# A change to a kernel

A Trainium2 kernel in raw Bass. Each change is traced through the code before it is run; then its result is given, and at the end why.

## The inputs

From the reference program:

~~~python
D_MODEL = 1024
BATCH = 1
SEQ = 2048
DEPTH = 1
CHUNK = 64
Q_BLOCK = 128
EPS = 1e-6
NEG_INF = -1e30
ATT_HEADS = 8
ATT_KV_HEADS = 2
ATT_HEAD_DIM = 64
ATT_Q_WIDTH = ATT_HEADS * ATT_HEAD_DIM
ATT_KV_WIDTH = ATT_KV_HEADS * ATT_HEAD_DIM
IDX_HEADS = 8
IDX_DIM = 32
TOPK_MAX = 256
ROPE_THETA = 500000.0
ROPE_FRACTION = 4
MLSTM_HEADS = 4
MLSTM_HEAD_DIM = 128
MLSTM_WIDTH = MLSTM_HEADS * MLSTM_HEAD_DIM
CONV_WIDTH = 4
N_GROUPS = 4
EXPERTS_PER_GROUP = 8
N_EXPERTS = N_GROUPS * EXPERTS_PER_GROUP
TOP_K_EXPERTS = 2
D_EXPERT = 512
MOE_BLOCK = 128
SPLIT_SIZES = (ATT_Q_WIDTH, ATT_KV_WIDTH, ATT_KV_WIDTH,
               IDX_HEADS * IDX_DIM, IDX_DIM, IDX_HEADS,
               MLSTM_WIDTH, MLSTM_WIDTH, MLSTM_WIDTH, MLSTM_WIDTH,
               MLSTM_HEADS, MLSTM_HEADS,
               D_MODEL, D_MODEL)
D_IN_PROJ = sum(SPLIT_SIZES)
kernel_name = 'hybrid_dsa_mlstm_hmoe_block'
~~~

The reference program's inputs, by name, type and shape:

~~~text
x: float32 [1, 2048, 1024]
positions: int32 [1, 2048]
g_norm_mix: float32 [1, 1024]
w_in: float32 [1, 1024, 5168]
g_q_att: float32 [1, 64]
g_k_att: float32 [1, 64]
w_conv_mlstm: float32 [1, 4, 1024]
b_conv_mlstm: float32 [1, 1024]
b_igate: float32 [1, 4]
b_fgate: float32 [1, 4]
g_norm_mlstm_out: float32 [1, 512]
w_proj_att: float32 [1, 512, 1024]
w_proj_mlstm: float32 [1, 512, 1024]
w_out: float32 [1, 1024, 1024]
g_norm_moe: float32 [1, 1024]
w_router_group: float32 [1, 1024, 4]
b_router_group: float32 [1, 4]
w_router_expert: float32 [1, 1024, 32]
b_router_expert: float32 [1, 32]
w_exp_gate: float32 [1, 32, 1024, 512]
w_exp_up: float32 [1, 32, 1024, 512]
w_exp_down: float32 [1, 32, 512, 1024]
~~~

## The kernel

This version passes the check below. Parts that the changes do not touch are left out, as marked.

~~~python
import math
from contextlib import ExitStack
import concourse.bass as bass
from concourse import mybir
import numpy as np
F32 = mybir.dt.float32
F32R = mybir.dt.float32r
BF16 = mybir.dt.bfloat16
I32 = mybir.dt.int32
U32 = mybir.dt.uint32
ALU = mybir.AluOpType
ACT = mybir.ActivationFunctionType
AX = mybir.AxisListType
P = 128
SEQ, DM = 2048, 1024
# ... lines 16 to 21 left out
AH, AKV, AD = 8, 2, 64
# ... lines 23 to 25 left out
MH, MD = 4, 128
# ... lines 27 to 43 left out
        self.eng, self.sem, self.done, self.at, self.k = eng, sem, 0, 0, 0
# ... lines 45 to 70 left out
        def sem(name):
            held.append(nc.alloc_semaphore(prefix + name))
            if name in first:
                nc.gpsimd.sem_inc(held[-1], START)
            return held[-1]
# ... lines 76 to 107 left out
def merge_and_output(pg, LG, BI, shared):
# ... lines 109 to 115 left out
    with ExitStack() as c:
        sb = lambda n, s, d=F32: c.enter_context(nc.sbuf_tensor("o_" + n, s, d))
        sem = pg.semaphores(c, "o_")
# ... lines 119 to 125 left out
        X, XT, SQ = sb("x", [P, 2, DM]), sb("xT", [P, KT, P]), sb("sq", [P, DM], BF16)
# ... lines 127 to 152 left out
        def _(sp):
# ... lines 154 to 177 left out
            def residual(t):
# ... lines 179 to 182 left out
                sp.dma_start(X[:, t % 2, :], i["x"][t * P:(t + 1) * P, :]).then_inc(x_in[t % 2], 16)
# ... lines 184 to 218 left out
        def _(pool):
# ... lines 220 to 225 left out
            for t in range(NT):
                rows, b = slice(t * P, (t + 1) * P), t % 2
                pool.wait_ge(x1_ok, t + 1)
                pool.dma_start(x1_d[rows, :], X[:, b, :]).then_inc(st1[b], 16)
# ... lines 230 to 235 left out
        def _(act):
# ... lines 237 to 266 left out
            def squares(t):
# ... lines 268 to 273 left out
                nc.scalar.activation(SQ[:, :], X[:, b, :], ACT.Square, accum_out=ss[:, b:b + 1]).then_inc(sq_ok, 1)
# ... lines 275 to 302 left out
        def _(dve):
# ... lines 304 to 345 left out
            def output(t):
# ... lines 347 to 349 left out
                v.scalar_tensor_tensor(out=X[:, b, :], in0=po[:, :], scalar=0.5, in1=X[:, b, :], op0=ALU.mult, op1=ALU.add).then_inc(x1_ok, 1)
# ... lines 351 to 355 left out
                v.scalar_tensor_tensor(out=XN[:, b, :], in0=X[:, b, :], scalar=rs[:, b:b + 1], in1=G[:, :],
# ... lines 357 to 391 left out
        def _(pe):
# ... lines 393 to 403 left out
            def transposes(t, z):
# ... lines 405 to 408 left out
                for k in range(4):
                    last = nc.tensor.transpose(pt[:, k, :], X[:, t % 2, (4 * z + k) * P:(4 * z + k + 1) * P], IDN[:, :])
# ... lines 411 to 450 left out
def route_and_experts(pg, LG, BI, shared):
# ... lines 452 to 455 left out
    with ExitStack() as c:
        sb = lambda n, s, d=F32: c.enter_context(nc.sbuf_tensor("e_" + n, s, d))
        sem = pg.semaphores(c, "e_", "y_ps ya_ok yv_ok")
# ... lines 459 to 463 left out
        TO, TOF, to, pad = sb("to", [P, NBLK], I32), sb("to_f", [P, NBLK]), sb("to_now", [P, 3], I32), sb("pad", [P, 1])
# ... lines 465 to 469 left out
        BE = sb("be", [1, LAST + 1], I32)
# ... lines 471 to 492 left out
        nb, be, bs, le, ef = sb("nb", [P, NE]), sb("blocks_end", [P, NE]), sb("bs", [P, 1, NE]), sb("le", [P, NE]), sb("ef", [P, 1])
# ... lines 494 to 520 left out
        def _(sp):
            def load_gate_up(e, cond, last=None):
                for u in range(KT):
                    if last is not None:
# ... lines 525 to 528 left out
            def load_down(e, cond, last=None):
                for k in range(KH):
                    if last is not None:
# ... lines 532 to 716 left out
        def _(act):
            act.wait_ge(ex_in, 1)
            nc.scalar.activation(ge, ge, ACT.Exp).then_inc(ex_ok, 1)
            act.wait_ge(ex_in, 2)
            nc.scalar.activation(xp[:, :, :], df[:, :, :], ACT.Exp).then_inc(ex_ok, 1)
# ... lines 722 to 733 left out
            def gate_up_weights(n, lo, hi, first=False):
                for u in range(lo, hi):
# ... lines 736 to 777 left out
        def _(dve):
# ... lines 779 to 789 left out
            def first_max(x, m, hot, pri, w):
                n = x.shape[2]
                s(v.tensor_reduce(m[:, :, 0], x, AX.X, ALU.max))
                s(v.tensor_tensor(pri, x, m.broadcast_to([P, NT, n]), ALU.is_equal))
                s(v.tensor_tensor(pri, pri, w.broadcast_to([P, NT, n]), ALU.mult))
                s(v.tensor_reduce(mt[:, :, 0], pri, AX.X, ALU.max))
# ... lines 796 to 800 left out
            s(v.tensor_reduce(il, sel.rearrange("p t g e -> p t e g"), AX.X, ALU.add))
# ... lines 802 to 806 left out
            s(v.tensor_reduce(gs[:, :, 0], ge, AX.X, ALU.add))
# ... lines 808 to 835 left out
            s(v.tensor_reduce(SLf[:, :, 0], T2.rearrange("p k t e -> p (k t) e"), AX.X, ALU.add))
# ... lines 837 to 871 left out
            def gate_up_weights(n, lo, hi):
                for u in range(lo, hi):
# ... lines 874 to 936 left out
def project_head(pg, h_hi, h_lo, w_raw, w_hi, w_lo):
    nc, i = pg.nc, pg.i
    proj = pg.dram("projT", (CT * P, SEQ))
    qh_d, kh_d = pg.dram("q_parts", (2, AH * AD, SEQ)), pg.dram("k_parts", (2, AKV * AD, SEQ))
# ... lines 941 to 944 left out
        sem = pg.semaphores(c)
        w_v = i["w_in"].rearrange("(k p) n -> p k n", p=P)
        head_operands(pg, c, sem, h_hi, h_lo, w_v, w_raw, w_hi, w_lo)
def head_operands(pg, c, sem, h_hi, h_lo, w_v, w_raw, w_hi, w_lo):
# ... lines 949 to 951 left out
    X, T1, T2, SQ = sb("x", [P, 3, 512]), sb("t1", [P, 2, 512]), sb("t2", [P, 512]), sb("sq", [P, 3, 512])
    HI, LO = sb("hi", [P, 2, 512], F32R), sb("lo", [P, 2, 512], F32R)
# ... lines 954 to 970 left out
    XT = 8
# ... lines 972 to 989 left out
    def _(sp):
        def load(m):
            tile = ORDER[m] if m < HEAD else m
            sp.wait_ge(wl_ok, m)
            sp.dma_start(w_raw[:, :, :], w_v[:, :, tile * P:(tile + 1) * P]).then_inc(w_in, 16)
        def store(u):
# ... lines 996 to 1002 left out
            for s, part in enumerate((HI, LO)):
# ... lines 1004 to 1007 left out
                elif tile == 4:
                    out = pg.d["k_parts"][s, :, cols(q)]
# ... lines 1010 to 1029 left out
        load(1)
        for t in range(XT, NT):
            tokens(t)
        for u in range(HUNITS + 3):
            if IDX <= u < KEY or PLAIN <= u < HUNITS:
                tile = ORDER[u // NCH]
                sp.wait_ge(x_ok, u + 1)
                sp.dma_start(proj[tile * P:(tile + 1) * P, cols(u % NCH)], X[:, u % 3, :]).then_inc(x_st[u % NCH], 16)
            if 3 <= u < PLAIN + 3:
                store(u - 3)
            if u % NCH == 2 and u // NCH + 2 < HEAD + READY:
                load(u // NCH + 2)
# ... lines 1042 to 1051 left out
    def _(pool):
# ... lines 1053 to 1068 left out
        for u in range(ROPED):
# ... lines 1070 to 1073 left out
            nc.gpsimd.tensor_tensor(T1[:, u % 2, :], X[:, u % 3, :], TAB[:, angle_table(u), cols(u % NCH)], ALU.mult).then_inc(t1_ok, 1)
    @block.tensor
    def _(pe):
# ... lines 1077 to 1107 left out
        def prepare(u):
# ... lines 1109 to 1111 left out
            if u < ROPED:
                if u >= 2:
                    pe.wait_ge(t2_ok, u - 1)
                nc.tensor.matmul(rot[:, u % 2, :], (turn_i if u < KEY else turn_a)[:, :], X[:, u % 3, :], start=True, stop=True).then_inc(rot_ok, 1)
# ... lines 1116 to 1118 left out
            elif u >= IDX:
                for t in range(4):
                    last = nc.tensor.transpose(aux[:, u % 2, t * P:(t + 1) * P], X[:, u % 3, t * P:(t + 1) * P], ident[:, :])
# ... lines 1122 to 1139 left out
    def _(act):
# ... lines 1141 to 1145 left out
        def take(u):
# ... lines 1147 to 1156 left out
            if KEY <= u < ROPED:
                g = 1 if u < KEY + NCH else 0
                nc.scalar.activation(X[:, u % 3, :], ps[:, u % 4, :], ACT.Identity, scale=gains[:, g:g + 1]).then_inc(x_ok, 1)
# ... lines 1160 to 1162 left out
            else:
                nc.scalar.copy(X[:, u % 3, :], ps[:, u % 4, :]).then_inc(x_ok, 1)
# ... lines 1165 to 1333 left out
SCORE_STEPS = [(n, h, lo, hi) for quad in QUADS for _, n in quad for h in range(IH) for lo, hi in pieces(n)]
AT_ONCE = 2 * KT
class Pace:
# ... lines 1337 to 1348 left out
    def total(self):
        for quad in QUADS:
            for _, n in quad:
                for h in range(IH):
                    for lo, hi in pieces(n):
                        self.score(hi - lo, h)
# ... lines 1355 to 1362 left out
def tail_and_index(pg, h_hi, h_lo, w_raw, w_hi, w_lo):
# ... lines 1364 to 1366 left out
    with ExitStack() as c:
        sb = lambda n, s, d=F32: c.enter_context(nc.sbuf_tensor("x_" + n, s, d))
        sem = pg.semaphores(c, "x_")
# ... lines 1370 to 1396 left out
        def _(sp):
            def load(m):
                at, w = cols(m)
                if m > READY:
                    sp.wait_ge(wl_ok, m - READY)
                sp.dma_start(w_raw[:, :, 0:w], w_v[:, :, at:at + w]).then_inc(w_in, 16)
# ... lines 1403 to 1409 left out
            for m in range(TAIL):
                store(NCH * m)
                store(NCH * m + 1)
                if m + 2 < TAIL:
                    load(m + 2)
# ... lines 1415 to 1419 left out
        def _(pool):
            def load(x):
                if x >= 2:
                    pool.wait_ge(z_ok, sum(IH * len(pieces(n)) for n in BLOCKS[:x - 1]))
                src = pg.d["iq_parts"].rearrange("s (h d) n -> s d h n", d=ID)
                for k in range(4):
                    pool.dma_start(IQ[k * ID:(k + 1) * ID, x % 2, :, :].bitcast(F32), src[k // 2, :, :, BLOCKS[x] * P:(BLOCKS[x] + 1) * P]
                                   ).then_inc(iq_in[x % 2], 16)
# ... lines 1428 to 1431 left out
            load(0)
            load(1)
            nc.gpsimd.memset(neg[:, :], NEG)
            nc.gpsimd.memset(onei[:, :], 1)
            for z in (cnt, need, thr):
                nc.gpsimd.memset(z[:, :], 1.0 if z is thr else 0.0)
# ... lines 1438 to 1441 left out
            for g, quad in enumerate(QUADS):
                for k in range(len(quad)):
                    if x + k + 2 < len(BLOCKS):
                        load(x + k + 2)
# ... lines 1446 to 1451 left out
        def _(pe):
# ... lines 1453 to 1472 left out
            def z(k):
                n, h, lo, hi = SCORE_STEPS[k]
                x = BLOCKS.index(n)
                if h == 0 and lo == 0:
# ... lines 1477 to 1479 left out
                for a in range(lo, hi, 512):
                    e = min(hi, a + 512)
                    last = nc.tensor.matmul(zp[:, k % 2, a - lo:e - lo], IQ[:, x % 2, h, :], IK[:, a:e], start=True, stop=True)
# ... lines 1483 to 1490 left out
            for quad in QUADS:
                for _, n in quad:
                    for h in range(IH):
                        for lo, hi in pieces(n):
                            pace.score(hi - lo, h)
# ... lines 1496 to 1509 left out
        def _(act):
# ... lines 1511 to 1530 left out
            def relu(k):
                n, h, lo, hi = SCORE_STEPS[k]
# ... lines 1533 to 1535 left out
                nc.scalar.activation(R[:, k % 2, 0:hi - lo], zp[:, k % 2, 0:hi - lo], ACT.Relu).then_inc(relu_ok, 1)
# ... lines 1537 to 1539 left out
            for g, quad in enumerate(QUADS):
                mine = [(j, n) for j, n in quad if j >= 2]
                act.wait_ge(m_ok, x)
                for _, n in quad:
                    for h in range(IH):
                        for lo, hi in pieces(n):
                            relu(k)
                            k += 1
                            pace.score(hi - lo, h)
# ... lines 1549 to 1575 left out
        def _(dve):
# ... lines 1577 to 1594 left out
            for g, quad in enumerate(QUADS):
                for j, n in quad:
# ... lines 1597 to 1599 left out
                    for h in range(IH):
                        for lo, hi in pieces(n):
                            acc, r = S[:, j, lo:hi], R[:, k % 2, 0:hi - lo]
# ... lines 1603 to 1610 left out
                            pace.score(hi - lo, h)
# ... lines 1612 to 1685 left out
def attend_and_recur(pg, shared):
# ... lines 1687 to 1689 left out
    sum_d, rec_d = pg.dram("exp_sums", (AH, SEQ)), pg.dram("inverse_sums", (AH, SEQ))
    NGRP = SEQ // 512
    RW = MH * NT
    m_d, wi_d, dec_d = pg.dram("m_neg_rows", (RW, P)), pg.dram("inter_rows", (RW, P)), pg.dram("decay_rows", (1, RW))
    end_d, car_d = pg.dram("chunk_ends", (RW, 2)), pg.dram("chunk_carry", (RW, 2))
    R4, E1, HALO = AH // AKV, MD + 1, CONV - 1
    KS_SCALE = MD ** -0.5
    AHEAD, RING = 4, 6
    STEPS = [(n, v) for n in range(NT) for v in range(AKV)]
    FIRST = [sum(n + 1 for n, _ in STEPS[:s]) for s in range(len(STEPS) + 1)]
    FLAT = FIRST[-1]
    at_nm, at_st, at = {0: 0}, {}, 1
    for s, (n, v) in enumerate(STEPS):
        for j in range(n + 1):
            at_st[s, j], at = at, at + 1
            if j == 0 and s + 1 < len(STEPS):
                at_nm[s + 1], at = at, at + 1
    def parts(n):
        return [(a, min(width(n), a + 512)) for a in range(0, width(n), 512)]
    LOG = [R4 * len(parts(n)) for n, _ in STEPS]
# ... lines 1710 to 1716 stand in the diff
    def unit_at(f, off):
        return UNITS_AT.index(f - off) if f - off in UNITS_AT else None
    LAG = 4
    V_AT = (3, 28, 60)
    SPLIT_AT = (8, 40, 80)
    def sums(d, g):
        return d[:, g * 512:(g + 1) * 512].rearrange("h (a b) -> h a b", b=32)
    def ended(f, off):
        return FIRST.index(f - off) - 1 if f - off in FIRST[1:] else None
    with ExitStack() as c:
        sb = lambda n, s, d=F32: c.enter_context(nc.sbuf_tensor("t_" + n, s, d))
        sem = pg.semaphores(c, "t_")
        idb, mxp = sb("ident_b", [P, P], BF16), sb("max_part", [P, 2, R4, 4])
        KS, K2 = sb("k", [P, AKV, SEQ], F32R), sb("k_shift", [P, AKV, SEQ], F32R)
        Q, Q2 = sb("q", [P, 4, AH, P], F32R), sb("q_shift", [P, 4, AH, P], F32R)
        MB = shared[:, 0:4096].bitcast(BF16).rearrange("p (s n) -> p s n", s=4)
        X, MN, WI = sb("m_X", [P, 2, 4, MH, P]), sb("m_MN", [P, 2, MH, P]), sb("m_WI", [P, 2, MH, P])
        units = [shared[:, lo:lo + n * w].rearrange("p (b w) -> p b w", b=n) for lo, n, w in ((4096, 3, 512), (5632, 2, 512), (6656, 3, HALO + 512))]
        CY, YM, GN = units[0], sb("m_Y", [P, 2, MH, P]), sb("m_gain", [P, MH, MD])
        OU, DEC = sb("out", [AD + 1, 2, R4, P]), sb("m_DEC", [P, MH, NT])
# ... lines 1737 to 1740 left out
        idf = sb("ident", [P, P])
        junk = sb("junk", [P, 2, 512], BF16)
        nmx = sb("neg_max", [P, RING, R4])
        PT = sb("probT", [P, 4, 512])
# ... lines 1745 to 1747 left out
        B2 = c.enter_context(nc.psum_tensor("t_B2", [P, 2, 512], F32))
        sum_in, rec_ok, rec_st = sem("sum_in"), sem("rec_ok"), sem("rec_st")
        gF, gI, ge, gl, gb, gd, gc, gM = (sb("g_" + n, [RW, P]) for n in ("F", "I", "e", "l", "b", "d", "cm", "M"))
        gW = sb("g_W", [RW, 4, P])
        bi, bf, one = (sb("g_" + n, [RW, 1]) for n in ("bi", "bf", "one"))
        ends, car, gx, gdec = sb("g_ends", [RW, 2]), sb("g_car", [RW, 2]), sb("g_x", [RW, 1]), sb("g_dec", [RW, 1])
        E4, C4, C2 = sb("g_E4", [MH, NT, 2]), sb("g_C4", [MH, NT + 1]), sb("g_C2", [MH, NT, 2])
        COL = sb("g_cols", [P, 4, MH, NT])
        U, TH = units[2], units[1]
        wt, bt = sb("v_w", [P, CONV, 2 * MH]), sb("v_b", [P, 2 * MH])
        CAUS = sb("m_caus", [P, P])
        QW, AR, MP, KW, T1, T2 = (sb("m_" + n, [P, MH, P]) for n in ("QW", "AR", "PT", "KW", "T1", "T2"))
        SQ = T2
        VO, CN, N1 = (sb("m_" + n, [P, MH, E1]) for n in ("VO", "CN", "N1"))
        den, rec, ss, ms, rs, sc = (sb("m_" + n, [P, MH]) for n in ("den", "rec", "ss", "ms", "rs", "sc"))
        inv = sb("m_powers", [P, 2, MH])
        SUM = sb("sums", [P, NGRP - 1, 32])
        hv = lambda z: z.rearrange("p (a b) n -> p a b n", b=2)
        wide = B2[:, :, :].rearrange("p a (b n) -> p a b n", b=2)[:, :, :, 0:E1]
        setup, idf_ok, idb_ok, row_ok = (sem(n) for n in ("setup", "idf_ok", "idb_ok", "row_ok"))
        k_in = [sem(f"k_in{q}") for q in range(NKC)]
# ... lines 1769 to 1774 stand in the diff
            "mask_set", "l_ok", "mx_ok", "nm_ok", "d_ok", "st_ok", "p_ok", "p_hi_ok", "p_lo_ok", "pv_ok", "out_ok", "v_hi_ok", "v_lo_ok"))
        g_w, g_ex, g_tr, g_ev, g_dma, own_s = (sem("g_" + n) for n in ("w", "ex", "tr", "ev", "dma", "own"))
        ss_ok, sc_ok, own_g = sem("m_ss_ok"), sem("m_scale_ok"), sem("own_g")
        g_in, c_in, taps = pg.sw_sem("t_g_in"), pg.sw_sem("t_u_in"), sem("u_taps_ok")
        u_in = [sem(f"u_in{b}") for b in range(3)]
        c_st = [sem(f"u_stored{b}") for b in range(3)]
        pad, y0_ok, tap_ok, th_ok, cy_ok = (sem("u_" + n) for n in ("pad", "y0_ok", "tap_ok", "th_ok", "out_ok"))
        x_in = [sem(f"m_x_in{b}") for b in range(2)]
        r_in = [sem(f"m_rows_in{b}") for b in range(2)]
        ym_st = [sem(f"m_stored{b}") for b in range(2)]
        (m_in, m_set, qw_ok, ar_ok, e_ok, s_ps, mp_ok, kw_ok, v_ps, vo_ok, n_ps, n1_ok, sq_ok, cs_ok, u_ps, cn_ok, t1_ok, h_ok, yt_ps, ym_ok) = (
            sem("m_" + n) for n in ("in", "set", "qw_ok", "ar_ok", "e_ok", "s_ps", "pt_ok", "kw_ok", "v_ps", "v_ok", "n_ps", "n1_ok", "sq_ok",
                                    "scaled_ok", "u_ps", "cn_ok", "t1_ok", "h_ok", "y_ps", "ym_ok"))
        block = c.enter_context(nc.Block())
        def queries(n):
            return pg.d["q_parts"].rearrange("s (h d) n -> s d h n", d=AD)[:, :, :, n * P:(n + 1) * P]
        def mask_loads(n):
            return 16 * (n // 4 if n % 4 < 2 else n // 4 + 1)
        def units_before(b, j):
            return len([k for k in range(j) if k % 3 == b])
        @block.sync
        def _(sp):
            def load(n):
                src = queries(n)
                for k in range(2):
                    sp.dma_start(Q[k * AD:(k + 1) * AD, n % 4, :, :].bitcast(F32), src[0]).then_inc(q_in[n % 4], 16)
                sp.dma_start(Q2[0:AD, n % 4, :, :].bitcast(F32), src[1]).then_inc(q2_in[n % 4], 16)
                if n >= 2:
                    sp.dma_start(MB[:, n % 4, 0:width(n)], pg.d["mask"][n][:, 0:width(n)]).then_inc(mk_in[n % 4], 16)
            def load_unit(j):
# ... lines 1805 to 1807 left out
                lo = max(0, q * 512 - HALO)
                sp.dma_start(U[:, b, HALO - (q * 512 - lo):HALO + 512], pg.d["projT"][C_MQK + m * P:C_MQK + (m + 1) * P, lo:(q + 1) * 512]
# ... lines 1810 to 1814 left out
            def load_chunk(k):
                b, at = k % 2, slice(k * P, (k + 1) * P)
                if k >= 2:
                    sp.wait_ge(ym_ok, k - 1)
                for z, row in ((2, C_MV), (3, C_MO)):
                    sp.dma_start(X[:, b, z, :, :], pg.d["projT"][row:row + MH * MD, at].rearrange("(h p) n -> p h n", p=P)).then_inc(x_in[b], 16)
            def load_convolved(k):
                b, at = k % 2, slice(k * P, (k + 1) * P)
                for s in range(3):
                    sp.wait_ge(c_st[s], 16 * units_before(s, 2 * MH * (k // 4 + 1)))
                for z in range(2):
                    sp.dma_start(X[:, b, z, :, :], qk_d[z * MH:(z + 1) * MH, :, at].rearrange("h p n -> p h n")).then_inc(x_in[b], 16)
            def load_rows(k):
                b = k % 2
                if k >= 2:
                    sp.wait_ge(ar_ok, k - 1)
                    sp.wait_ge(qw_ok, k - 1)
                for to, rows in ((MN, m_d), (WI, wi_d)):
                    sp.dma_start(to[:, b, :, :], rows.rearrange("(h c) n -> c h n", c=NT)[k].partition_broadcast(P)).then_inc(r_in[b], 16)
            def load_keys(q):
                part = slice(q * 512, (q + 1) * 512)
                keys = pg.d["k_parts"].rearrange("s (v d) n -> s d v n", d=AD)[:, :, :, part]
                for k in range(2):
                    sp.dma_start(KS[k * AD:(k + 1) * AD, :, part].bitcast(F32), keys[k]).then_inc(k_in[q], 16)
                sp.dma_start(K2[0:AD, :, part].bitcast(F32), keys[0]).then_inc(k2_in[q], 16)
            def load_values(q):
# ... lines 1841 to 1849 stand in the diff
            load(3)
            load_keys(1)
            sp.dma_start(GN[:, :, :].rearrange("p h n -> p (h n)"), i["g_norm_mlstm_out"].partition_broadcast(P)).then_inc(m_in, 16)
            def side(f):
                if f in (28, 60):
                    load_keys(2 + f // 60)
                if f in V_AT:
                    load_values(V_AT.index(f) + 1)
                if f == 4:
                    sp.wait_ge(g_w, 1)
                    sp.dma_start(end_d, ends[:, :]).then_inc(g_dma, 16)
                if f == 6:
                    sp.wait_ge(g_dma, 16)
                    sp.dma_start(E4[:, :, :], end_d.rearrange("(h c) k -> h c k", c=NT)).then_inc(g_dma, 16)
                if f == 9:
                    sp.wait_ge(g_w, 2)
                    sp.dma_start(car_d.rearrange("(h c) k -> h c k", c=NT), C2[:, :, :]).then_inc(g_dma, 16)
                if f == 11:
                    sp.wait_ge(g_dma, 48)
                    sp.dma_start(car[:, :], car_d).then_inc(g_dma, 16)
# ... lines 1870 to 1878 left out
                j = unit_at(f, 4)
                if j is not None:
                    store_unit(j)
                    if j + 3 < len(UNITS_AT):
                        load_unit(j + 3)
                k = chunk_at(f, -13)
                if k and k > 1:
                    load_chunk(k)
                k = chunk_at(f, -11)
                if k and k > 1:
                    load_convolved(k)
                k = chunk_at(f, -24)
                if k and k > 1:
                    load_rows(k)
                if f == CHUNK0 - 11:
                    load_rows(0)
                if f == CHUNK0 - 9:
                    load_chunk(0)
                if f == CHUNK0 - 6:
                    load_convolved(0)
                if f == CHUNK0 - 3:
# ... lines 1900 to 1902 left out
                k = chunk_at(f, 18)
                if k is not None:
                    sp.wait_ge(ym_ok, k + 1)
                    sp.dma_start(ym_d[:, :, k * P:(k + 1) * P], YM[:, k % 2, :, :]).then_inc(ym_st[k % 2], 16)
            def merge_operands(f, steps):
                stored = len([k for k in range(NT) if CHUNK0 + PERIOD * k + 18 < f])
# ... lines 1909 to 1911 left out
                for b in range(3):
                    sp.wait_ge(c_st[b], 16 * units_before(b, len(UNITS_AT)))
# ... lines 1914 to 1928 left out
            for f in range(FLAT + 20):
                s = ended(f, 1)
                if s is not None and STEPS[s][1] == 1 and STEPS[s][0] + 4 < NT:
                    n = STEPS[s][0]
                    sp.wait_ge(st_ok, at_st[s, n] + 1)
                    load(n + 4)
                if s is not None and STEPS[s] == (NT - 2, 1):
# ... lines 1936 to 1938 left out
                if s is not None:
# ... lines 1940 to 1955 left out
        def _(pool):
# ... lines 1957 to 1966 left out
            identity(nc, pool, idf[:, :], idf_ok)
            pool.wait_ge(idb_ok, 2)
            pool.wait_ge(idf_ok, 2)
# ... lines 1970 to 1979 left out
            own(g.memset(K2[AD:AD + 1, :, 0:512].bitcast(F32), 1.0))
            g.memset(VH[:, :, :, AD:AD + 1].bitcast(F32), 1.0).then_inc(row_ok, 1)
            def diagonal(s):
# ... lines 1983 to 1985 left out
                for h in range(R4):
                    last = g.tensor_scalar(D[:, s % RING, h, :], idf[:, :], nmx[:, s % RING, h:h + 1], None, ALU.mult)
# ... lines 1988 to 1991 left out
            def side(f):
                if f in SPLIT_AT:
                    values_low(SPLIT_AT.index(f) + 1)
                k = chunk_at(f, -3)
                if k is not None:
# ... lines 1997 to 2000 left out
                    g.tensor_tensor(QW[:, :, :], X[:, k % 2, 0], WI[:, k % 2], ALU.mult).then_inc(qw_ok, 1)
                k = chunk_at(f, -6)
                if k is not None:
                    pool.wait_ge(r_in[k % 2], 32 * (k // 2 + 1))
                    if k:
                        pool.wait_ge(mp_ok, k)
                    g.tensor_tensor(AR[:, :, :], MN[:, k % 2], CAUS[:, :].unsqueeze(1).broadcast_to([P, MH, P]), ALU.add).then_inc(ar_ok, 1)
                k = chunk_at(f, 7)
                if k is not None:
                    pool.wait_ge(n_ps, k + 1)
                    if k:
                        pool.wait_ge(cn_ok, k)
                    else:
                        pool.wait_ge(m_in, 32)
                    g.tensor_tensor(CN[:, :, :], CN[:, :, :], DEC[:, :, k:k + 1].broadcast_to([P, MH, E1]), ALU.mult).then_inc(cs_ok, 1)
                k = chunk_at(f, 9)
                if k is not None:
                    pool.wait_ge(ss_ok, k + 1)
                    if k:
                        pool.wait_ge(t1_ok, k)
                    small(g.tensor_tensor(rec[:, :], den[:, :], inv[:, 0, :], ALU.pow))
                    small(g.tensor_tensor(ms[:, :], ss[:, :], rec[:, :], ALU.mult))
                    small(g.tensor_tensor(ms[:, :], ms[:, :], rec[:, :], ALU.mult))
# ... lines 2024 to 2030 stand in the diff
                        pool.wait_ge(yt_ps, k)
                    g.tensor_tensor(T2[:, :, :], T1[:, :, :], GN[:, :, :], ALU.mult).then_inc(h_ok, 1)
            pool.wait_ge(row_ok, 1)
            for s in range(AHEAD):
                diagonal(s)
            values_low(0)
            pool.wait_ge(vl_ok, 1)
            pool.wait_ge(d_ok, AHEAD)
            g.memset(K2[AD:AD + 1, :, 512:SEQ].bitcast(F32), 1.0).then_inc(row_ok, 1)
            pool.wait_ge(row_ok, 2)
            own(g.memset(CAUS[:, :], 0.0))
            own(g.affine_select(out=CAUS[:, :], in_=CAUS[:, :], compare_op=ALU.is_ge, fill=NEG, base=0,
                                pattern=[[1, P]], channel_multiplier=-1))
            g.memset(inv[:, 0, :], -1.0)
            g.memset(inv[:, 1, :], -0.5)
            g.memset(VO[:, :, MD:E1], 1.0)
            g.memset(CN[:, :, :], 0.0).then_inc(m_set, 1)
            pool.wait_ge(m_set, 1)
            for s, (n, v) in enumerate(STEPS):
                for j in range(n + 1):
                    side(FIRST[s] + j)
                if s + AHEAD < len(STEPS):
                    diagonal(s + AHEAD)
            for f in range(FLAT, FLAT + 20):
                side(f)
        @block.tensor
        def _(pe):
            made = 0
            def logits(s, x):
                n, v = STEPS[s]
                h, (lo, hi) = v * R4 + x // len(parts(n)), parts(n)[x % len(parts(n))]
                if x == 0 and v == 0:
# ... lines 2063 to 2068 stand in the diff
            def shift_row(s):
                u = at_nm[s]
                pe.wait_ge(d_ok, s + 1)
                if u >= 2:
                    pe.wait_ge(p_ok, u - 1)
                nc.tensor.matmul(ST[:, u % 2, :], ROW[:, :], D[:, s % RING, :, :].rearrange("p h n -> p (h n)"),
                                 start=True, stop=True).then_inc(st_ok, 1)
            def logits_t(s, j):
                n, v = STEPS[s]
                u = at_st[s, j]
                if j == 0:
                    pe.wait_ge(p_ok, at_nm[s] + 1)
                    if v == 0:
                        if n >= 2:
                            pe.wait_ge(mk_in[n % 4], mask_loads(n))
                        else:
                            pe.wait_ge(mk_set, 1)
                pe.wait_ge(p_ok, u - 1)
                if n == j == 4 and v == 0:
                    pe.wait_ge(row_ok, 2)
                o = ST[:, u % 2, :]
                keys = slice(j * P, (j + 1) * P)
                nc.tensor.matmul(o, KS[:, v, keys], Q[:, n % 4, v * R4:(v + 1) * R4, :], start=True, stop=False)
                nc.tensor.matmul(o, MB[:, n % 4, keys], idb[:, :].unsqueeze(1).broadcast_to([P, R4, P]), start=False, stop=False)
                if v == 0 and j == 0:
                    pe.wait_ge(q2_in[n % 4], 16 * (n // 4 + 1))
                if v == 0 and n == j and j % 4 == 0:
                    pe.wait_ge(k2_in[j // 4], 16)
                nc.tensor.matmul(o, K2[0:AD + 1, v, keys], Q2[0:AD + 1, n % 4, v * R4:(v + 1) * R4, :], start=False, stop=True).then_inc(st_ok, 1)
# ... lines 2098 to 2109 left out
            def side(f):
                if f == 17:
                    pe.wait_ge(g_w, 3)
                    pe.wait_ge(g_ex, 6)
                    for z in range(4):
                        last = nc.tensor.transpose(B2[:, 0, z * RW:(z + 1) * RW], gW[:, z, :], idf[0:RW, 0:RW])
                    last.then_inc(g_tr, 1)
                k = chunk_at(f, 15)
                if k is not None:
                    pe.wait_ge(h_ok, k + 1)
                    pe.wait_ge(cn_ok, k + 1)
                    for h in range(MH):
                        last = nc.tensor.transpose(B2[:, 1, h * P:(h + 1) * P], T2[:, h, :], idf[:, :])
                    last.then_inc(yt_ps, 1)
                k = chunk_at(f, 0)
                if k is not None:
                    pe.wait_ge(x_in[k % 2], 64 * (k // 2 + 1))
                    if k:
                        pe.wait_ge(cn_ok, k)
                    else:
                        pe.wait_ge(g_ev, 1)
# ... lines 2131 to 2149 stand in the diff
                    pe.wait_ge(vo_ok, k + 1)
                    pe.wait_ge(qw_ok, k + 1)
                    pe.wait_ge(m_set, 1)
                    for h in range(MH):
                        o = wide[:, h // 2, h % 2, :]
                        nc.tensor.matmul(o, QW[:, h, :], CN[:, h, :], start=True, stop=False)
                        last = nc.tensor.matmul(o, MP[:, h, :], VO[:, h, :], start=False, stop=True)
                    last.then_inc(n_ps, 1)
                k = chunk_at(f, 9)
                if k is not None:
                    pe.wait_ge(n1_ok, k + 1)
                    for h in range(MH):
                        last = nc.tensor.matmul(wide[:, h // 2, h % 2, :], KW[:, h, :], VO[:, h, :], start=True, stop=True)
                    last.then_inc(u_ps, 1)
            for s in range(AHEAD):
                for x in range(LOG[s]):
                    logits(s, x)
                    made += 1
            pe.wait_ge(row_ok, 1)
            pe.wait_ge(idb_ok, 2)
# ... lines 2170 to 2189 left out
        def _(act):
            a = nc.scalar
            def shift_row(s):
                n, v = STEPS[s]
                act.wait_ge(st_ok, at_nm[s] + 1)
                a.copy(Q2[AD:P, n % 4, v * R4:(v + 1) * R4, :],
                       ST[AD:P, at_nm[s] % 2, :].rearrange("p (h n) -> p h n", n=P)).then_inc(p_ok, 1)
            def side(f):
                if f == 1:
                    act.wait_ge(setup, 1)
                    act.wait_ge(own_s, 2)
                    a.activation(ge[:, :], gl[:, :], ACT.Exp, scale=-1.0).then_inc(g_ex, 1)
                    act.wait_ge(g_ex, 1)
                    a.activation(gl[:, :], ge[:, :], ACT.Ln, bias=one[:, :]).then_inc(g_ex, 1)
                if f == 15:
                    act.wait_ge(g_w, 3)
                    for z in range(1, 4):
                        a.activation(gW[:, z, :], gW[:, z, :], ACT.Exp).then_inc(g_ex, 1)
                    a.activation(gdec[:, :], gdec[:, :], ACT.Exp).then_inc(g_ex, 1)
                j = unit_at(f, 0)
                if j is not None:
                    m, b = j % (2 * MH), j % 3
                    if j == 0:
                        act.wait_ge(pad, 1)
                        act.wait_ge(taps, 1)
                    act.wait_ge(u_in[b], 16 * (j // 3 + 1))
# ... lines 2216 to 2222 stand in the diff
                        act.wait_ge(cy_ok, j - 1)
                    a.activation(TH[:, j % 2, :], CY[:, j % 3, :], ACT.Tanh).then_inc(th_ok, 1)
                k = chunk_at(f, -3)
                if k is not None:
                    act.wait_ge(ar_ok, k + 1)
                    act.wait_ge(g_ev, 1)
                    for h in range(MH):
                        last = a.activation(AR[:, h, :], AR[:, h, :], ACT.Exp, bias=COL[:, 0, h, k:k + 1])
                    last.then_inc(e_ok, 1)
                    act.wait_ge(x_in[k % 2], 64 * (k // 2 + 1))
                    a.activation(X[:, k % 2, 3], X[:, k % 2, 3], ACT.Tanh, scale=0.5).then_inc(e_ok, 1)
                k = chunk_at(f, 4)
                if k is not None:
                    act.wait_ge(v_ps, k + 1)
                    act.wait_ge(m_set, 1)
                    if k:
                        act.wait_ge(u_ps, k)
                    a.copy(VO[:, :, 0:MD], B2[:, 0, :].rearrange("p (h n) -> p h n", n=P)).then_inc(vo_ok, 1)
                k = chunk_at(f, 7)
                if k is not None:
# ... lines 2243 to 2245 left out
                    a.copy(hv(N1[:, :, :]), wide).then_inc(n1_ok, 1)
                    act.wait_ge(n1_ok, k + 1)
                    a.activation(den[:, :], N1[:, :, MD], ACT.Abs).then_inc(sq_ok, 1)
                    if k:
                        act.wait_ge(yt_ps, k)
                    a.activation(SQ[:, :, :], N1[:, :, 0:MD], ACT.Square).then_inc(sq_ok, 1)
            for k in range(2):
                act.dma_start(Q[k * AD:(k + 1) * AD, 0, :, :].bitcast(F32), queries(0)[0]).then_inc(q_in[0], 16)
            act.dma_start(Q2[0:AD, 0, :, :].bitcast(F32), queries(0)[1]).then_inc(q2_in[0], 16)
            def values_high(q):
                act.wait_ge(v_in[q], 16)
                a.copy(VH[:, 4 * q:4 * q + 4, :, 0:AD], VR[:, :, :, :]).then_inc(vh_ok, 1)
            def probabilities_high(s, j):
                f = FIRST[s] + j
                act.wait_ge(p_ok, at_st[s, j] + 1)
                if f >= LAG + 1:
                    act.wait_ge(pv_ok, f - LAG)
                a.copy(PH[:, f % (LAG + 1), :], PT[:, f % 4, :]).then_inc(ph_ok, 1)
            def out(s):
                act.wait_ge(pv_ok, FIRST[s + 1])
# ... lines 2266 to 2271 stand in the diff
                for j in range(n + 1):
                    u, f = at_st[s, j], FIRST[s] + j
                    if ended(f, LAG) is not None:
                        out(ended(f, LAG))
                    act.wait_ge(st_ok, u + 1)
                    if f >= 4:
                        act.wait_ge(pl_ok, f - 3)
                    a.activation(PT[:, f % 4, :], ST[:, u % 2, :], ACT.Exp).then_inc(p_ok, 1)
                    if j == 0 and s + 1 < len(STEPS):
                        shift_row(s + 1)
                    probabilities_high(s, j)
                    if f in SPLIT_AT:
                        values_high(SPLIT_AT.index(f) + 1)
                    side(f)
            for f in range(FLAT, FLAT + 20):
                if ended(f, LAG) is not None:
                    out(ended(f, LAG))
                side(f)
        @block.vector
        def _(dve):
# ... lines 2292 to 2294 left out
            def maximum(s, x, seen):
# ... lines 2296 to 2302 left out
                lo, hi = parts(n)[p]
# ... lines 2304 to 2306 left out
                v_.tensor_tensor_reduce(junk[:, seen % 2, 0:hi - lo], L[:, seen % 3, 0:hi - lo], MB[:, n % 4, lo:hi], 1.0, -3e38,
                                        ALU.add, ALU.max, mxp[:, s % 2, h, p:p + 1]).then_inc(mx_ok, 1)
            def probabilities_low(f):
# ... lines 2310 to 2312 left out
                v_.tensor_tensor(PL[:, f % (LAG - 1), :], PT[:, f % 4, :], PH[:, f % (LAG + 1), :].bitcast(F32), ALU.subtract).then_inc(pl_ok, 1)
            def negated(s, seen):
                dve.wait_ge(mx_ok, seen)
                v_.tensor_reduce(nmx[:, s % RING, :], mxp[:, s % 2, :, 0:len(parts(STEPS[s][0]))], AX.X, ALU.max, negate=True).then_inc(nm_ok, 1)
            def side(f):
# ... lines 2318 to 2342 left out
                    own(v_.tensor_tensor(gx[:, :], ends[:, 0:1], car[:, 1:2], ALU.subtract))
                    v_.tensor_tensor(gdec[:, :], gx[:, :], car[:, 0:1], ALU.add)
                    v_.tensor_scalar(gW[:, 3, :], gd[:, :], gx[:, :], None, ALU.add)
                    v_.tensor_scalar(gW[:, 1, :], gM[:, :], -1.0, car[:, 0:1], ALU.mult, ALU.add)
                    own(v_.tensor_tensor(gW[:, 2, :], gb[:, :], gM[:, :], ALU.add))
                    v_.tensor_scalar(gW[:, 2, :], gW[:, 2, :], -1.0, None, ALU.mult)
                    v_.tensor_copy(gW[:, 0, :], gd[:, :])
                    v_.tensor_scalar(gM[:, :], gM[:, :], -1.0, None, ALU.mult).then_inc(g_w, 1)
                if f == 18:
                    dve.wait_ge(g_tr, 1)
                    v_.tensor_copy(COL[:, :, :, :].rearrange("p k h c -> p (k h c)"), B2[:, 0, 0:4 * RW]).then_inc(g_ev, 1)
                    dve.wait_ge(m_in, 16)
                    own(v_.tensor_scalar(GN[:, :, :], GN[:, :, :], 0.5 * MD ** 0.5, None, ALU.mult))
                j = unit_at(f, 0)
                if j is not None:
                    m, b = j % (2 * MH), j % 3
                    dve.wait_ge(y0_ok, j + 1)
                    for t in range(1, CONV):
                        ins = v_.scalar_tensor_tensor(out=CY[:, b, :], in0=U[:, b, t:t + 512], scalar=wt[:, t, m:m + 1], in1=CY[:, b, :],
                                                      op0=ALU.mult, op1=ALU.add)
# ... lines 2363 to 2369 stand in the diff
                                            op0=ALU.add, op1=ALU.mult).then_inc(cy_ok, 1)
                k = chunk_at(f, 1)
                if k is not None:
                    dve.wait_ge(s_ps, 2 * k + 1)
                    dve.wait_ge(e_ok, 2 * k + 1)
                    if k:
                        dve.wait_ge(u_ps, k)
                    v_.scalar_tensor_tensor(out=MP[:, :, :], in0=B2[:, 0, :].rearrange("p (h n) -> p h n", n=P), scalar=KS_SCALE, in1=AR[:, :, :],
                                            op0=ALU.mult, op1=ALU.mult).then_inc(mp_ok, 1)
                k = chunk_at(f, 16)
                if k is not None:
                    dve.wait_ge(yt_ps, k + 1)
                    dve.wait_ge(e_ok, 2 * k + 2)
                    if k >= 2:
# ... lines 2384 to 2390 stand in the diff
                        dve.wait_ge(u_ps, k)
                    v_.scalar_tensor_tensor(out=KW[:, :, :], in0=B2[:, 1, :].rearrange("p (h n) -> p h n", n=P), scalar=KS_SCALE,
                                            in1=COL[:, 3, :, k:k + 1].broadcast_to([P, MH, P]), op0=ALU.mult, op1=ALU.mult).then_inc(kw_ok, 1)
                k = chunk_at(f, 8)
                if k is not None:
                    dve.wait_ge(sq_ok, 2 * k + 2)
                    if k:
# ... lines 2398 to 2404 stand in the diff
                        dve.wait_ge(h_ok, k)
                    v_.tensor_tensor(T1[:, :, :], N1[:, :, 0:MD], sc[:, :].unsqueeze(2).broadcast_to([P, MH, MD]), ALU.mult).then_inc(t1_ok, 1)
                k = chunk_at(f, 10)
                if k is not None:
                    dve.wait_ge(cs_ok, k + 1)
                    dve.wait_ge(u_ps, k + 1)
                    v_.tensor_tensor(hv(CN[:, :, :]), hv(CN[:, :, :]), wide, ALU.add).then_inc(cn_ok, 1)
            for s in range(AHEAD):
                for x in range(LOG[s]):
                    maximum(s, x, seen)
                    seen += 1
                negated(s, seen)
            for s, (n, v) in enumerate(STEPS):
                x = 0
                for j in range(n + 1):
                    if FIRST[s] + j > 1:
                        probabilities_low(FIRST[s] + j - 2)
                    while x < due(s, j):
                        maximum(s + AHEAD, x, seen)
                        seen, x = seen + 1, x + 1
# ... lines 2425 to 2434 left out
def build(nc, ins, out):
    pg = Prog(nc, ins)
    pg.out = out
# ... lines 2438 to 2445 left out
    with ExitStack() as c:
        shared = c.enter_context(nc.sbuf_tensor("shared", [P, 2 * 4096 + 16], F32))
        pg.early = {n: nc.alloc_semaphore("early_" + n) for n in ("p", "inverse", *(f"y{k}" for k in range(8)))}
        attend_and_recur(pg, shared)
        LG, BI = c.enter_context(nc.sbuf_tensor("logits", [P, NT, NG + NE], F32)), c.enter_context(nc.sbuf_tensor("router_bias", [P, 1, NG + NE], F32))
        c.enter_context(nc.sbuf_tensor("to_512_bytes", [P, 104], F32))
# ... lines 2452 to 2465 left out
~~~

## The check

Each version is built for the chip and then run in the instruction-level simulator with its race detector on. The run must end, and the outputs must be finite and agree with the reference within bounds. A version can fail by a data race, a semaphore race, a deadlock, NaN or inf, wrong values, a read of memory that it has not written, or a refusal by the build. The simulator fills memory that was never written with NaN and refuses most reads of bytes that still belong to an earlier tile. The race detector takes semaphore waits and drains, with what follows from them, as order. Queue order serves between TensorE's matmuls and transposes, except in the row-tile case below; on another engine it does not order a compute instruction's write after an earlier compute instruction's read, whatever the distance. It also counts as data races, when nothing orders them, two engines on one PSUM bank and 32-partition quadrant, reads included; two matmuls from different row tiles of one tiling mode into one bank and quadrant; and two Pool instructions in which different Q7 cores both read or both write the same 16 partitions, the cores being counted from each operand's start partition. A wait on an engine's compute instruction covers its earlier compute instructions. Most reads of SBUF or PSUM bytes last written under another tensor's name are refused, padding included.

## Change 1, to the kernel above

~~~diff
--- before.py
+++ after.py
@@ -1710,7 +1710,7 @@
     def due(s, j):
         return LOG[s + AHEAD] * (j + 1) // (STEPS[s][0] + 1) if s + AHEAD < len(STEPS) else 0
     CHUNK0, PERIOD, NKC = 32, 15, 4
-    UNITS_AT = [1 + 5 * m // 2 if q == 0 else CHUNK0 + 4 * PERIOD * (q - 1) - 11 + 7 * m for q in range(4) for m in range(2 * MH)]
+    UNITS_AT = [1 + 5 * m // 2 if q == 0 else CHUNK0 + 4 * PERIOD * (q - 1) + PERIOD * (m // 2 - 1) + (6, 13)[m % 2] for q in range(4) for m in range(2 * MH)]
     def chunk_at(f, off):
         c, r = divmod(f - CHUNK0 - off, PERIOD)
         return c if r == 0 and 0 <= c < NT else None
@@ -1769,6 +1769,7 @@
         v_in = [sem(f"v_in{q}") for q in range(NKC)]
         q_in, q2_in = ([sem(f"{z}_in{b}") for b in range(4)] for z in ("q", "q_high"))
         k2_in = [sem(f"k_high_in{q}") for q in range(NKC)]
+        k_rest = sem("k_rest_in")
         mk_in = [sem(f"mask_in{b}") for b in range(4)]
         y_st = [sem(f"y_stored{b}") for b in range(2)]
         mk_set, l_ok, mx_ok, nm_ok, d_ok, st_ok, p_ok, ph_ok, pl_ok, pv_ok, ou_ok, vh_ok, vl_ok = (sem(n) for n in (
@@ -1841,9 +1842,16 @@
                 if q:
                     sp.wait_ge(vl_ok, q)
                 sp.dma_start(VR[:, :, :, :], pg.d["v"][:, 4 * q:4 * q + 4]).then_inc(v_in[q], 16)
-            load_keys(0)
-            load_values(0)
-            load(1)
+            keys = pg.d["k_parts"].rearrange("s (v d) n -> s d v n", d=AD)[:, :, :, 0:512]
+            for lo in (0, 256):
+                for k in range(2):
+                    sp.dma_start(KS[k * AD:(k + 1) * AD, :, lo:lo + 256].bitcast(F32), keys[k][:, :, lo:lo + 256]).then_inc(k_rest if lo else k_in[0], 16)
+                if lo == 0:
+                    for k in range(2):
+                        sp.dma_start(Q[k * AD:(k + 1) * AD, 1, :, :].bitcast(F32), queries(1)[0]).then_inc(q_in[1], 16)
+                    sp.dma_start(K2[0:AD, :, 0:512].bitcast(F32), keys[0]).then_inc(k2_in[0], 16)
+                    sp.dma_start(Q2[0:AD, 1, :, :].bitcast(F32), queries(1)[1]).then_inc(q2_in[1], 16)
+                    load_values(0)
             load(2)
             for j in range(3):
                 load_unit(j)
@@ -2024,7 +2032,7 @@
                     small(g.tensor_scalar(ms[:, :], ms[:, :], MD * EPS, None, ALU.add))
                     small(g.tensor_tensor(rs[:, :], ms[:, :], inv[:, 1, :], ALU.pow))
                     g.tensor_tensor(sc[:, :], rec[:, :], rs[:, :], ALU.mult).then_inc(sc_ok, 1)
-                k = chunk_at(f, 11)
+                k = chunk_at(f, 12)
                 if k is not None:
                     pool.wait_ge(t1_ok, k + 1)
                     if k:
@@ -2063,6 +2071,8 @@
                     pe.wait_ge(q_in[n % 4], 32 * (n // 4 + 1))
                 if n == lo // P and v == 0:
                     pe.wait_ge(k_in[lo // 512], 32)
+                if n == 2 and x == 0 and v == 0:
+                    pe.wait_ge(k_rest, 32)
                 if made >= 3:
                     pe.wait_ge(mx_ok, made - 2)
                 nc.tensor.matmul(L[:, made % 3, 0:hi - lo], Q[:, n % 4, h, :], KS[:, v, lo:hi], start=True, stop=True).then_inc(l_ok, 1)
@@ -2131,19 +2141,17 @@
                     for h in range(MH):
                         last = nc.tensor.matmul(B2[:, 0, h * P:(h + 1) * P], X[:, k % 2, 1, h, :], X[:, k % 2, 0, h, :], start=True, stop=True)
                     last.then_inc(s_ps, 1)
-                k = chunk_at(f, 2)
-                if k is not None:
-                    if k:
-                        pe.wait_ge(ym_ok, k)
-                    for h in range(MH):
-                        last = nc.tensor.transpose(B2[:, 1, h * P:(h + 1) * P], X[:, k % 2, 1, h, :], idf[:, :])
-                    last.then_inc(s_ps, 1)
                 k = chunk_at(f, 3)
                 if k is not None:
                     pe.wait_ge(mp_ok, k + 1)
                     for h in range(MH):
                         last = nc.tensor.transpose(B2[:, 0, h * P:(h + 1) * P], X[:, k % 2, 2, h, :], idf[:, :])
                     last.then_inc(v_ps, 1)
+                    if k:
+                        pe.wait_ge(ym_ok, k)
+                    for h in range(MH):
+                        last = nc.tensor.transpose(B2[:, 1, h * P:(h + 1) * P], X[:, k % 2, 1, h, :], idf[:, :])
+                    last.then_inc(s_ps, 1)
                 k = chunk_at(f, 6)
                 if k is not None:
                     pe.wait_ge(kw_ok, k + 1)
@@ -2216,7 +2224,7 @@
                     if j >= 3:
                         act.wait_ge(c_st[b], 16 * (j // 3))
                     a.activation(CY[:, b, :], U[:, b, 0:512], ACT.Identity, scale=wt[:, 0, m:m + 1], bias=bt[:, m:m + 1]).then_inc(y0_ok, 1)
-                j = unit_at(f, 1)
+                j = unit_at(f, 2)
                 if j is not None:
                     act.wait_ge(tap_ok, j + 1)
                     if j >= 2:
@@ -2266,6 +2274,8 @@
                 if s >= 2:
                     act.wait_ge(y_st[s % 2], 48 * (s // 2))
                 a.copy(OU[:, s % 2, :, :], O[0:AD + 1, :, :]).then_inc(ou_ok, 1)
+            act.wait_ge(idf_ok, 2)
+            a.activation(PT[:, 3, 0:1], idf[:, 0:1], ACT.Exp)
             shift_row(0)
             values_high(0)
             for s, (n, v) in enumerate(STEPS):
@@ -2363,7 +2373,7 @@
                         if t < CONV - 1:
                             own(ins)
                     ins.then_inc(tap_ok, 1)
-                j = unit_at(f, 2)
+                j = unit_at(f, 3)
                 if j is not None:
                     dve.wait_ge(th_ok, j + 1)
                     v_.scalar_tensor_tensor(out=CY[:, j % 3, :], in0=TH[:, j % 2, :], scalar=1.0, in1=CY[:, j % 3, :],
@@ -2384,7 +2394,7 @@
                         dve.wait_ge(ym_st[k % 2], 16 * (k // 2))
                     v_.scalar_tensor_tensor(out=YM[:, k % 2, :, :], in0=X[:, k % 2, 3], scalar=1.0, in1=B2[:, 1, :].rearrange("p (h n) -> p h n", n=P),
                                             op0=ALU.add, op1=ALU.mult).then_inc(ym_ok, 1)
-                k = chunk_at(f, 3)
+                k = chunk_at(f, 4)
                 if k is not None:
                     dve.wait_ge(s_ps, 2 * k + 2)
                     if k:
@@ -2398,7 +2408,7 @@
                         dve.wait_ge(sc_ok, k)
                     v_.tensor_tensor(den[:, :], den[:, :], COL[:, 2, :, k], ALU.max)
                     v_.tensor_reduce(ss[:, :], SQ[:, :, :], AX.X, ALU.add).then_inc(ss_ok, 1)
-                k = chunk_at(f, 10)
+                k = chunk_at(f, 11)
                 if k is not None:
                     dve.wait_ge(sc_ok, k + 1)
                     if k:
~~~

### Trace

1. The hunks in order:
 - `UNITS_AT` changes for q ≥ 1 (CY, TH, U, load and store times).
 - New semaphore `k_rest`.
 - The SP prologue splits keys 0:512 into two halves and writes out `load(1)` by hand (KS, K2, Q and Q2 slot 1).
 - Pool writes T2 at chunk offset 12 instead of 11.
 - PE `logits` waits on `k_rest` at n == 2.
 - PE moves the K transposes (B2 bank 1) from offset 2 to the end of offset 3.
 - ACT tanh of a unit goes from 1 to 2.
 - ACT gains an early Exp into PT[:, 3, 0:1].
 - DVE unit finish goes from 2 to 3, KW from 3 to 4, T1 from 10 to 11.

2. `UNITS_AT` by hand. q = 0 stays 1, 3, 6, 8, 11, 13, 16, 18. q = 1 gives 23, 30, 38, 45, 53, 60, 68, 75. q = 2 gives 83 to 135, q = 3 gives 143 to 195. The list rises strictly, so `index` is unambiguous and all semaphores count units in order.

3. Do the convolved loads still follow their stores? `load_convolved(k)` for k > 1 stands at f = 21 + 15k. k = 4 is f = 81 and needs 16 units; the last is stored at 75 + 4 = 79. k = 8 is f = 141 against 139, and k = 12 is f = 201 against 199. `load_convolved(0)` at 26 needs eight units, the last stored at 22. SP therefore never waits for a store that stands later on its own queue. The merge waits for all units and comes after 199, since the step (14, 1) ends at flat index 240.

4. Do the later tanh and finish steps break the CY or TH rings? Unit 0: y0 and taps at 1, tanh at 3, finish at 4, store at 5. Unit 3 reuses CY slot 0 at f = 8 and waits `c_st[0]` ≥ 16. The tightest pair is unit 3 stored at 12 and unit 6 at 16, or unit 4 stored at 15 and unit 7 at 18. Both leave room. TH slot j % 2 is guarded by `cy_ok, j - 1`: tanh 2 at f = 8 needs unit 0 finished at f = 4.

 With spacing 2, ACT at f = 3 issues y0 of unit 1 and then tanh of unit 0, which waits `tap_ok` ≥ 1 from DVE's f = 1. DVE at f = 6 taps unit 2 (y0 from ACT's f = 6) and then finishes unit 1 with `th_ok` ≥ 2 from ACT's f = 5. No wait points at a later step, so no cycle forms. The store waits on `cy_ok`, now raised at offset 3, before SP's offset 4.

5. The prologue loads. `keys[k][:, :, lo:lo + 256]` is [64, 2, 256], the shape of `KS[k * AD:(k + 1) * AD, :, lo:lo + 256]`. Plane k goes to partition half k, as `load_keys` does. `k_in[0]` gets 2 × 16 = 32 from the low half and `k_rest` gets 32 from the high half. Both consumers wait for the full 32, so no partial count is used; the Trainium skill's DMA page says only the full increment means landed data. `q_in[1]` gets 32, `q2_in[1]` 16 and `k2_in[0]` 16, as before. `load(1)` carried no mask load, since n < 2. `load_values(0)` has q = 0 and does not wait, so the second half is issued without a block.

6. Who reads KS columns 256:512 first? Steps 0 to 3 are n = 0, 0, 1, 1. The definition of `width` is left out. The wait `n == lo // P` for `k_in`, with n = 4 the first to reach lo = 512, fits (n + 1) * P, so n = 1 stops at column 256. `logits_t` reads keys j ≤ n, also below 256 for n ≤ 1. The first n = 2 reader is `logits(4, 0)`, which takes the new wait `n == 2 and x == 0 and v == 0`, and the PE queue puts all later readers behind it. `logits_t` for step 4 comes after its own logits through the maximum and the shift row. The suspicion closes, with `width` resting on that consistency.

7. The early Exp writes `PT[:, 3, 0:1]` from `idf[:, 0:1]`. `act.wait_ge(idf_ok, 2)` matches the count that Pool itself waits for after `identity`, so idf is written. The output is never consumed: at f = 3 the ordinary Exp rewrites PT[:, 3, :]. Is that second write ordered after the first? In f = 0 ACT executes `act.wait_ge(p_ok, at_st[s, j] + 1)` on its own later instruction, and that covers the earlier Exp. No increment is attached, so `p_ok` is not shifted. Operands are F32 SBUF, legal on ScalarE. Pool's lines before `identity` are left out; the printed ones show no ACT dependency.

8. K transposes at offset 3. Bank 1 was last read by DVE's YM of chunk k-1; the moved `pe.wait_ge(ym_ok, k)` travels with the block. DVE does that YM at chunk k's offset 1, needing `yt_ps` k from PE's offset 0, so it is reachable. `s_ps` still goes to 2k + 1 at offset 0 and 2k + 2 at offset 3, one queue, same order. `v_ps` now fires before them, and by `v_ps` alone ACT could copy bank 0 while PE writes bank 1. The Trainium skill's PSUM page counts a collision per bank and quadrant; these are different banks. The later `wide` write over both banks waits `kw_ok` and `vo_ok`, covering both readers.

9. KW at offset 4 waits `s_ps` 2k + 2 (PE offset 3) and PE wants `kw_ok` at 6. X slot z = 1 is overwritten by `load_convolved(k + 2)`, behind `load_chunk(k + 2)` with `ym_ok` ≥ k + 1, which follows the K transposes through `yt_ps`.

10. T1 at 11 now follows CN at 10 in DVE order. Who relied on `cn_ok` implying T1 done? PE at 15 waits both `h_ok` and `cn_ok`; h_ok follows t1_ok. ACT's next N1 write has waits partly left out, but its input n_ps of chunk k + 1 lies behind PE's offset 15 of chunk k, hence behind `h_ok` and T1's read. Pool's `sc` and `rec` rewrite waits `t1_ok, k`. T1's own rewrite waits `h_ok, k`.

11. Pool T2 at 12 waits `t1_ok` k + 1, which follows DVE's SQ read at 8 and ACT's SQ write; `yt_ps, k` covers PE's old read. PE wants it at 15. Chain: Pool 9, DVE 11, Pool 12, PE 15, DVE 16; no cycle. The last chunk's 257 + 18 = 275 lies below FLAT + 20 = 292.

12. Weighing: no fault appears on the printed lines. The riskiest new access is the read of KS columns 256:512, closed by `pe.wait_ge(k_rest, 32)` ahead of the first n = 2 logits; next is the unsignalled PT write, closed by the `p_ok` wait. The forecast is a pass, with residual doubt in left-out lines.

Verdict before the run: it passes the check (chance of passing: 88 in 100).

### Result

The version passed the check.

## Why change 1 passed

A near version failed with a semaphore race:

~~~text
SemaphoreRace: SP (I-11066) increments semaphore 121:t_k_in0 from 32 to 48 and is not ordered after PE (I-12346)'s wait for it >= 32, which can be met by SP (I-11059) (incremented it to 16), SP (I-11060) (incremented it to 32) and also by SP (I-11060) (incremented it to 32) and this update: on hardware the wait may pass after either.
~~~

From that version to this one:

~~~diff
--- before.py
+++ after.py
@@ -1770,4 +1770,5 @@
         q_in, q2_in = ([sem(f"{z}_in{b}") for b in range(4)] for z in ("q", "q_high"))
         k2_in = [sem(f"k_high_in{q}") for q in range(NKC)]
+        k_rest = sem("k_rest_in")
         mk_in = [sem(f"mask_in{b}") for b in range(4)]
         y_st = [sem(f"y_stored{b}") for b in range(2)]
@@ -1845,5 +1846,5 @@
             for lo in (0, 256):
                 for k in range(2):
-                    sp.dma_start(KS[k * AD:(k + 1) * AD, :, lo:lo + 256].bitcast(F32), keys[k][:, :, lo:lo + 256]).then_inc(k_in[0], 16)
+                    sp.dma_start(KS[k * AD:(k + 1) * AD, :, lo:lo + 256].bitcast(F32), keys[k][:, :, lo:lo + 256]).then_inc(k_rest if lo else k_in[0], 16)
                 if lo == 0:
                     for k in range(2):
@@ -2072,5 +2073,5 @@
                     pe.wait_ge(k_in[lo // 512], 32)
                 if n == 2 and x == 0 and v == 0:
-                    pe.wait_ge(k_in[0], 64)
+                    pe.wait_ge(k_rest, 32)
                 if made >= 3:
                     pe.wait_ge(mx_ok, made - 2)
@@ -2274,4 +2275,6 @@
                     act.wait_ge(y_st[s % 2], 48 * (s // 2))
                 a.copy(OU[:, s % 2, :, :], O[0:AD + 1, :, :]).then_inc(ou_ok, 1)
+            act.wait_ge(idf_ok, 2)
+            a.activation(PT[:, 3, 0:1], idf[:, 0:1], ACT.Exp)
             shift_row(0)
             values_high(0)
~~~

The easiest place to break was the split of the first key load. Four DMAs now fill `KS` columns 0:512, and PE must pass its first wait, `pe.wait_ge(k_in[lo // 512], 32)`, after only the first two. The line that keeps this right is `.then_inc(k_rest if lo else k_in[0], 16)`. `k_in[0]` ends at 32, which only the low-half pair can supply. `pe.wait_ge(k_rest, 32)` then guards columns 256:512 before the first n = 2 logits.

The near version sent all four increments to `k_in[0]` and waited for 64 at n = 2. Its message names the result: SP (I-11066) raises `t_k_in0` from 32 to 48, unordered after PE (I-12346)'s wait for 32. Five other loads sit between the halves, but issue order on SP does not order completions.

The deciding rule comes from the message: a wait may not be one that can also be met by a later increment ordered neither after the wait nor after the increments that the wait counted. The Trainium skill's page "DMA: Bandwidth & Descriptors" gives the chip reason. Two DMAs in flight on one semaphore can fill each other's count before the earlier data has landed. With `k_rest`, neither semaphore receives an increment beyond its waited value. The early Exp in the same diff carries no increment and plays no part in that message.

The trace in hindsight. The forecast was right. Step 5 decided it: "`k_in[0]` gets 2 × 16 = 32 from the low half and `k_rest` gets 32 from the high half", with both waits for the full count. It did not spell out that sharing one semaphore would be the fault.

One step has a false count. Step 4 says "The tightest pair is unit 3 stored at 12 and unit 6 at 16"; that gap is 4. The smallest is 3: unit 0 stored at 5 and unit 3 at 8, 2 at 10 and 5 at 13, 4 at 15 and 7 at 18.

Step 6 inferred `width`, step 7 relied partly on left-out Pool lines, and step 10 on left-out ACT waits. The pass settles those doubts for the checker only; the chip was not run.

To carry over. When one DMA load is split into parts with separate waits, check that no part's increments go to a semaphore with an earlier, smaller wait when they are ordered neither after that wait nor after the increments that it counts; issue order on SP does not separate them.
